# A change to a kernel

A Trainium2 kernel in raw Bass. Each change is traced through the code before it is run; then its result is given, and at the end why.

## The inputs

From the reference program:

~~~python
D_MODEL = 1024
BATCH = 1
SEQ = 512
DEPTH = 1
HG_HEADS = 8
HG_DK = 128
HG_DV = D_MODEL // HG_HEADS
HG_CHUNK = 64
RET_HEADS = 8
RET_DV = D_MODEL // RET_HEADS
RET_DK = RET_DV // 2
RET_CHUNK = 128
ROPE_BASE = 10000.0
EPS = 1e-6
HG_Q = HG_HEADS * HG_DK
HG_V = HG_HEADS * HG_DV
RET_Q = RET_HEADS * RET_DK
RET_V = RET_HEADS * RET_DV
SPLITS = [HG_Q, HG_Q, HG_V, HG_V, RET_Q, RET_Q, RET_V, RET_V, D_MODEL, D_MODEL]
D_IN = sum(SPLITS)
DEPTH_2 = 2
N_A_LAYERS = DEPTH_2 // 2
N_B_LAYERS = DEPTH_2 - N_A_LAYERS
CONV_WIDTH = 31
HEAD_DIM = 64
N_HEADS = D_MODEL // HEAD_DIM
N_KV_HEADS = N_HEADS // 4
GROUP = N_HEADS // N_KV_HEADS
WINDOW = 128
BLOCK = 128
N_BUCKETS = 32
MAX_DISTANCE = 128
D_FF = -(-8 * D_MODEL // (3 * 256)) * 256
NEG_INF = -1e30
_drawn_inputs = setup_inputs
def setup_inputs(seed=0):
    out = dict(first_inputs(seed))
    for name, value in second_inputs(seed + 1).items():
        if name != "x":
            out[name + "_2"] = value
    return out
def setup_inputs(seed=0):
    import zlib
    import numpy as np
    out = dict(_drawn_inputs(seed))
    spreads = {}
    factors = {'norm_g': 3.268,
     'b_ada': 3.12,
     'hg_lb_logits': 7.003,
     'hg_norm_g': 8.0,
     'ret_norm_g': 8.0,
     'conv_b_pw1_2': 3.627,
     'conv_ln_b_2': 3.868,
     'norm_kv_2': 4.274,
     'sinks_2': 8.0}
    for name, (base, spread) in spreads.items():
        noise = np.random.default_rng([zlib.crc32(name.encode()), seed]).standard_normal(out[name].shape)
        drawn = base * np.exp(spread * noise) if base else spread * noise
        out[name] = __import__('jax').numpy.asarray(drawn.astype(out[name].dtype))
    for name, factor in factors.items():
        out[name] = (out[name] * factor).astype(out[name].dtype)
    return out
~~~

## The kernel

This version passes the check below. Parts that the changes do not touch are left out, as marked.

~~~python
from contextlib import ExitStack
import numpy as np
import concourse.bass as bass
from concourse import mybir
F32 = mybir.dt.float32
F32R = mybir.dt.float32r
I32 = mybir.dt.int32
ACT = mybir.ActivationFunctionType
ALU = mybir.AluOpType
AX_X = mybir.AxisListType.X
P = 128
T = 512
D = 1024
KC = D // P
# ... lines 15 to 22 left out
ROT_HALF = RET_DK // 2
TAPS = 31
# ... lines 25 to 27 left out
AH = 16
KVH = 4
HD = 64
BAND = 256
REACH = 383
NEG = -1e30
ADA_CHUNKS = 2 * KC
# ... lines 35 to 47 left out
        for part, n in enumerate(FF_PARTS):
# ... lines 49 to 55 left out
START, QUADS = phase_starts()
VEC = {}
# ... lines 58 to 62 left out
    VEC[_name] = _at
    _at += _n
VECS = _at
# ... lines 66 to 69 left out
LAST_LOW = 2
class Steps:
    def __init__(self, eng, sem):
        self.eng, self.sem = eng, sem
        self.base, self.local, self.i, self.per = 0, 0, None, 0
    def enter(self, i, per):
        self.base, self.local, self.i, self.per = self.base + self.local, 0, i, per
    def leave(self, trips):
        assert self.local == self.per, (self.local, self.per)
        self.base, self.local, self.i, self.per = self.base + trips * self.per, 0, None, 0
    def mark(self, ins):
        ins.then_inc(self.sem, 1)
        self.local += 1
        return self.local
    def wait(self, local=None):
        v = self.base + (self.local if local is None else local)
        self.eng.wait_ge(self.sem, v if self.i is None else self.i * self.per + v)
    def done(self, ins):
        self.mark(ins)
        self.wait()
def program(nc, weights, ada_in, c_in, xT, vec_in, sinks_in, rel_in, ret_tab, lvl_in, eye_in, tri_in, hot_in, ident_in,
            rel_scratch, outT):
    ctx = ExitStack()
    with ctx:
        def sb(name, shape, dt=F32, where=ctx):
            return where.enter_context(nc.sbuf_tensor(name, shape, dt))
        def sem(name):
            return ctx.enter_context(nc.semaphore(name))
# ... lines 98 to 105 left out
        x0 = sb("x0", [P, KC, T], where=xa_mem)
        xa_mem.close()
        xa_hi = sb("xa_hi", [P, KC, T], F32R)
        xa_lo = sb("xa_lo", [P, KC, T], F32R)
        vec = sb("vec", [P, VECS])
        ones = sb("ones", [P, P])
        ident = sb("ident", [P, P])
# ... lines 113 to 118 stand in the diff
        rstd = sb("rstd", [P, T])
        hbuf = sb("hbuf", [P, 4, T])
        sink = sb("sink", [P, AH])
        sink_neg = sb("sink_neg", [P, AH])
        row_min = sb("row_min", [P, 2, NT])
        row_all = sb("row_all", [P, 2, NT])
        row_sum = sb("row_sum", [P, 2, NT])
# ... lines 126 to 134 left out
        mix_gain = sb("mix_gain", [P, KC], where=first)
# ... lines 136 to 138 left out
        ada_w = sb("ada_w", [P, ADA_CHUNKS, D], where=ada_mem)
        c_wide = sb("c_wide", [P, 2, D], where=ada_mem)
# ... lines 141 to 166 left out
        bias = sb("bias", [P, AH, BAND], where=second)
# ... lines 168 to 183 left out
        qT = sb("qT", [P, 2, T], where=attn_mem)
        scores = sb("scores", [P, 2, NT, BAND], where=attn_mem)
        pT = sb("pT", [P, 2, 2 * NT - 1, P], where=attn_mem)
        attn_mem.close()
        end_mem = ExitStack()
        y = sb("y", [P, KC, T], where=end_mem)
        end_mem.close()
        second.close()
        gps = ctx.enter_context(nc.psum_tensor("gps", [P, SLOTS, T], F32))
        aps = ctx.enter_context(nc.psum_tensor("aps", [P, 4, T], F32))
        raw_in = [sem(f"raw_in{j}") for j in range(SLOTS)]
        hi_ready = [sem(f"hi_ready{j}") for j in range(SLOTS)]
        lo_ready = [sem(f"lo_ready{j}") for j in range(SLOTS)]
        tile_done = [sem(f"tile_done{j}") for j in range(SLOTS)]
        evicted = [sem(f"evicted{j}") for j in range(SLOTS)]
        bank_full = [sem(f"bank_full{b}") for b in range(4)]
        taken = [sem(f"taken{b}") for b in range(4)]
        act_own = sem("act_own")
        dve_own = sem("dve_own")
        consts_in = sem("consts_in")
        vec_loaded = sem("vec_loaded")
        c_loaded = sem("c_loaded")
        ada_loaded = [sem(f"ada_loaded{n}") for n in range(KC)]
        c_wide_ready = sem("c_wide_ready")
        x_in = [sem(f"x_in{n}") for n in range(2)]
        tabs_in = sem("tabs_in")
        res_in = sem("res_in")
        hot_in_sem = sem("hot_in_sem")
# ... lines 212 to 218 stand in the diff
        second_ready = sem("second_ready")
        both_ready = sem("both_ready")
        sum_done = sem("sum_done")
        rstd_ready = sem("rstd_ready")
        h_ready = sem("h_ready")
        xh_ready = sem("xh_ready")
        x_ready = sem("x_ready")
# ... lines 226 to 272 left out
        def vcol(name, c=0):
            return vec[:, VEC[name] + c:VEC[name] + c + 1]
        def vdyn(name, c):
            return vec[:, bass.ds(c + VEC[name], 1)]
# ... lines 277 to 292 left out
        X_MIX, X_CONV_IN, X_PW2, X_FF0, X_KV, X_Q, X_FF1 = range(7)
        U_LV = (0, 15)
        U_SC = (7, 22)
        U_AV = ((11, 12), (26, 27))
        U_NORM = ((13, 14), (28, 29))
        USES = (8, 8, 7, 7)
        block = ctx.enter_context(nc.Block())
        @block.sync
        def _(sp):
# ... lines 302 to 315 stand in the diff
            sp.dma_start(eye_mask[:], eye_in).then_inc(consts_in, 16)
            sp.dma_start(tri[:], tri_in).then_inc(consts_in, 16)
            sp.dma_start(sink[:], sinks_in.to_broadcast([P, AH])).then_inc(consts_in, 16)
            with sp.Fori(1, QUADS) as i:
                for j in range(SLOTS):
                    sp.wait_ge(lo_ready[j], i + 1)
                    load(i, j)
            for c in range(KC):
                sp.wait_ge(y_ready, c + 1)
                sp.dma_start(outT[c * P:(c + 1) * P, :], y[:, c, :]).then_inc(out_done, 16)
            sp.wait_ge(out_done, 16 * KC)
        @block.gpsimd
        def _(pool):
            TT = nc.gpsimd.tensor_tensor
            for j in range(SLOTS):
                pool.sem_inc(lo_ready[j], 1)
# ... lines 332 to 342 stand in the diff
                        w_low(p * (PAIR_CHUNKS // SLOTS) + (START["pairs"] + c // SLOTS), c % SLOTS)
            for c in range(FIRST_LOW):
                pool.wait_ge(m_hi, c + 1)
                TT(xa_lo[:, c, :], mixed[:, c, :], xa_hi[:, c, :].bitcast(F32), ALU.subtract).then_inc(m_lo, 1)
            w_low(START["w_out"], 3)
            with pool.Fori(START["w_out"] + 1, START["pw1"]) as i:
                for j in range(SLOTS):
                    w_low(i, j)
            for j in range(3):
                w_low(START["pw1"], j)
            def low(m):
                pool.wait_ge(glu_high, m + 1)
                TT(glu_lo[:, m % 2, :], glu[:, DVE_CONV + m, :], glu_hi[:, m % 2, :].bitcast(F32), ALU.subtract)\
                    .then_inc(glu_low, 1)
            pool.wait_ge(both_ready, 1)
            w_low(START["pw1"], 3)
            with pool.Fori(START["pw1"] + 1, START["pw2"]) as i:
                for j in range(SLOTS):
                    w_low(i, j)
            low(0)
            w_low(START["pw2"], 0)
            w_low(START["pw2"], 1)
            low(1)
            w_low(START["pw2"], 2)
            low(2)
            total = hbuf[:, 3, :]
            for n, c in enumerate(range(1, KC - 1)):
# ... lines 370 to 375 left out
                TT(total, conv[:, 0, :] if n == 0 else total, conv[:, c, :], ALU.add).then_inc(conv_sum, 1)
            w_low(START["pw2"], 3)
            with pool.Fori(START["pw2"] + 1, QUADS) as i:
                for j in range(SLOTS):
                    w_low(i, j)
        @block.scalar
        def _(act):
            own = Steps(act, act_own)
            def w_high(I, j):
                act.wait_ge(raw_in[j], I * 16 + 16)
                act.wait_ge(tile_done[j], I + 1)
                nc.scalar.copy(w_hi[:, j, :], w_raw[:, j, :]).then_inc(hi_ready[j], 1)
            def ahead(I, j):
                if not isinstance(I, int) or I * SLOTS + j + 3 < QUADS * SLOTS:
                    w_high(I + (j + 3) // SLOTS, (j + 3) % SLOTS)
            def full(I, j):
                act.wait_ge(tile_done[j], I + 2)
                return gps[:, j, :]
# ... lines 394 to 396 left out
                if c >= 2:
                    act.wait_ge(sum_done, SUMS[n] - KC + c - 1)
                nc.scalar.activation(sq[:, c % 2, :], src, ACT.Square).then_inc(sq_ready, 1)
            def rms_finish(n):
                act.wait_ge(sum_done, SUMS[n])
                own.done(nc.scalar.activation(lnv[:], aps[:, 0, :], ACT.Ln, bias=eps_col[:], scale=1.0 / D))
# ... lines 403 to 416 stand in the diff
            act.wait_ge(made, 1)
            rms_finish(RMS_MIX)
# ... lines 419 to 429 stand in the diff
                def chunk(c):
                    ahead(at(c), c % SLOTS)
                    return full(at(c), c % SLOTS)
                def bank(u):
                    act.wait_ge(bank_full[u % 4], p * USES[u % 4] + (u // 4 + 1))
                    return aps[:, u % 4, :]
                def decays(e):
                    act.wait_ge(exps_ready, p * 2 + (e + 1))
                    nc.scalar.activation(kt[:], kt[:], ACT.Exp)
                    nc.scalar.activation(hbuf[:, 0, :], hbuf[:, 0, :], ACT.Exp)
                    nc.scalar.activation(hbuf[:, 1, :], cum[:, e, :], ACT.Exp).then_inc(decay_ready, 1)
                def far_scores(e):
                    u = U_LV[e] + 5
                    nc.scalar.copy(at_h[:, P:T], bank(u)[:, 0:3 * P]).then_inc(taken[u % 4], 1)
                    b = bank(u + 1)
                    nc.scalar.copy(at_h[:, T + 2 * P:2 * T], b[:, 0:2 * P])
                    nc.scalar.copy(at_h[:, 2 * T + 3 * P:3 * T], b[:, 2 * P:3 * P]).then_inc(taken[(u + 1) % 4], 1)
                def head_square(e, r):
                    nc.scalar.activation(hbuf[:, 2 + r, :], bank(U_AV[e][r]), ACT.Square).then_inc(osq_ready, 1)
                def head_rstd(e):
# ... lines 450 to 456 left out
                    for r, dst in enumerate((lnv, rstd)):
                        u = U_NORM[e][r]
                        act.wait_ge(taken[u % 4], p * USES[u % 4] + (u // 4 + 2))
                        nc.scalar.activation(dst[:], dst[:], ACT.Exp, scale=-0.5).then_inc(hnorm, 1)
                for e in range(2):
                    nc.scalar.activation(forget[:, e, :], chunk(e), ACT.Sigmoid).then_inc(evicted[e], 1)
                act.wait_ge(gates_used, p * 4 + 1)
                for e in range(2):
                    nc.scalar.activation(sq[:, e, :], chunk(2 + e), ACT.Sigmoid).then_inc(q_sig, 1)
# ... lines 466 to 480 left out
                for n in range(2):
                    b = full(at(6 + n), 2 + n)
                    nc.scalar.copy(rqk[:, n, :], b)
                    for r in range(0, P, ROT_HALF):
                        o = r ^ ROT_HALF
                        last = nc.scalar.copy(unit[o:o + ROT_HALF, n, :], b[r:r + ROT_HALF, :])
                    last.then_inc(evicted[2 + n], 1)
# ... lines 488 to 494 left out
                def gate_product(c, e, first):
                    b = chunk(c) if c < PAIR_CHUNKS - 1 else full(at(c), c % SLOTS)
                    if first:
# ... lines 498 to 500 left out
                        nc.scalar.activation(sq[:, e, :], b, ACT.Sigmoid).then_inc(gate_sig, 1)
                    else:
                        act.wait_ge(evicted[(c - 2) % SLOTS], at(c - 2) + 2)
                        nc.scalar.activation(sq[:, e, :], b, ACT.Sigmoid).then_inc(evicted[c % SLOTS], 1)
# ... lines 505 to 523 left out
            act.dma_start(res[:], xT.rearrange("(k p) t -> p k t", p=P)).then_inc(res_in, 16)
            for c in range(KC):
                if c in (0, KC - 1):
                    act.wait_ge(mixed_ready, 2 * PAIRS + (0 if c == 0 else 1))
                nc.scalar.copy(xa_hi[:, c, :], mixed[:, c, :]).then_inc(m_hi, 1)
# ... lines 529 to 531 left out
            nc.scalar.copy(tap_hi[:], taps[:, :, DVE_CONV:]).then_inc(taps_high, 1)
# ... lines 533 to 549 left out
            nc.scalar.activation(sq[:, 0, :], lnv[:], ACT.Exp, scale=-1.0).then_inc(rstd_ready, 1)
# ... lines 551 to 553 left out
            nc.scalar.activation(sq[:, 0, :], lnv[:], ACT.Exp, scale=-0.5).then_inc(second_ready, 1)
            act.wait_ge(rel_copied, 2)
            act.dma_start(rel_scratch, rel_rows[:, None, :].to_broadcast([AH, P, REACH + 1])).then_inc(rel_out, 16)
            def diagonals(m, groups):
                hi, lo = ((diag_hi, diag_lo), (turn_hi, turn_lo))[m % 2]
                for g in groups:
                    for k in range(g * TAP_GROUP, min((g + 1) * TAP_GROUP, TAPS)):
                        nc.scalar.mul(hi[:, k, :], ident[:], tap_hi[:, k, m:m + 1].bitcast(F32))
                        last = nc.scalar.mul(lo[:, k, :], ident[:], tap_lo[:, k, m:m + 1].bitcast(F32))
                    last.then_inc(diag_ready, 1)
            def split_high(m):
                c = DVE_CONV + m
                act.wait_ge(evicted[2 * (c % 2)], START["pw1"] + c // 2 + 2)
                nc.scalar.copy(glu_hi[:, m % 2, :], glu[:, c, :]).then_inc(glu_high, 1)
            nc.scalar.preload_act_table(ACT.Sigmoid)
            act.wait_ge(taps_ready, 1)
            for c in range(KC):
# ... lines 571 to 576 left out
                nc.scalar.activation(conv[:, c, :], conv[:, c, :], ACT.Sigmoid, bias=vcol("b_pw1", c + KC)).then_inc(sig_ready, 1)
                if c == DVE_CONV:
                    act.wait_ge(rel_out, 16)
                    band = bass.AP(rel_scratch.tensor, P - 1, [[REACH, P], [P * (REACH + 1), AH], [1, BAND]])
                    act.dma_start(bias[:], band).then_inc(bias_in, 16)
# ... lines 582 to 600 left out
            for c in range(KC):
                act.wait_ge(h_ready, KC + c + 1)
                nc.scalar.activation(conv[:, c, :], hbuf[:, c % 4, :], ACT.Silu, bias=vcol("ln_b", c))
                nc.scalar.activation(xa_hi[:, c, :], hbuf[:, c % 4, :], ACT.Silu, bias=vcol("ln_b", c))\
                  .then_inc(xh_ready, 1)
# ... lines 606 to 608 left out
            def ffn(layer, hidden, n_next, gain=None, dst=None):
                for part, n in enumerate(FF_PARTS):
                    f0 = layer * FF_CHUNKS + sum(FF_PARTS[:part])
                    with act.Fori(0, n // 2) as i:
                        I = i + START[f"up{layer}{part}"]
                        for m in range(2):
# ... lines 615 to 619 left out
                            nc.scalar.copy(hidden[:, bass.ds(i * 2 + m, 1), :], hbuf[:, 2 * m:2 * m + 1, :]).then_inc(ff_hi, 1)
# ... lines 621 to 626 left out
            I = START["kv"]
# ... lines 628 to 650 left out
            def attention_high(c):
                act.wait_ge(o_full, c + 1)
                nc.scalar.copy(xb_hi[:, c, :], gps[:, c % SLOTS, :]).then_inc(o_hi, 1)
            def attention_exp(c):
                for e in range(2):
                    hh = 2 * c + e
                    for n in range(NT):
                        s = scores[:, e, n, P if n == 0 else 0:BAND]
                        act.wait_ge(min_ready, NT * hh + n + 1)
                        nc.scalar.activation(s, s, ACT.Exp, bias=row_min[:, e, n:n + 1], scale=-1.0,
                                             accum_out=row_sum[:, e, n:n + 1])
# ... lines 662 to 677 left out
        def _(dve):
            own = Steps(dve, dve_own)
            TT, TS, STT = nc.vector.tensor_tensor, nc.vector.tensor_scalar, nc.vector.scalar_tensor_tensor
# ... lines 681 to 690 left out
            def x_build(src, gain, hi, lo):
                dve.wait_ge(rstd_ready, RMS_LN + 1)
                def h(c):
                    STT(hbuf[:, c % 4, :], src[:, c, :], gain(c), rstd[:], ALU.mult, ALU.mult).then_inc(h_ready, 1)
                for c in range(3):
                    h(c)
                for c in range(KC):
                    dve.wait_ge(xh_ready, KC * X_PW2 + c + 1)
                    TT(lo[:, c, :], src[:, c, :], hi[:, c, :].bitcast(F32), ALU.subtract).then_inc(x_ready, 1)
                    if c + 3 < KC:
                        h(c + 3)
            def gain_low(b, c, gain, hi, lo):
                dve.wait_ge(xh_ready, KC * b + c + 1)
                STT(lo[:, c, :], res[:, c, :], gain(c), hi[:, c, :].bitcast(F32), ALU.mult, ALU.subtract).then_inc(x_ready, 1)
            nc.vector.memset(ones[:], 1.0)
            nc.vector.memset(eps_col[:], EPS).then_inc(made, 1)
            own.done(nc.vector.memset(reset[:], 1.0))
            own.done(nc.vector.memset(reset[:, :].rearrange("p (t s) -> p t s", s=P)[:, :, 0:1], 0.0))
            own.done(nc.vector.memset(at_h[:], 0.0))
            dve.wait_ge(vec_loaded, 16)
            l0, l1 = (vec[:, VEC[n]:VEC[n] + KC] for n in ("lb0", "lb1"))
            own.done(TT(lbt[:, 2, :], l0, l1, ALU.max))
            TT(lbt[:, 0, :], l0, lbt[:, 2, :], ALU.subtract)
# ... lines 714 to 747 stand in the diff
            own.done(nc.vector.reciprocal(lbt[:, 1, :], lbt[:, 0, :]))
            own.done(TT(lower[:], lbt[:, 2, :], lbt[:, 1, :], ALU.mult))
            own.done(TS(one_minus[:], lower[:], -1.0, 1.0, ALU.mult, ALU.add))
            with dve.Fori(0, PAIRS) as p:
                own.enter(p, PAIR_STEPS)
                def at(c):
                    return p * (PAIR_CHUNKS // SLOTS) + (START["pairs"] + c // SLOTS)
                def chunk(c):
                    return full(at(c), c % SLOTS)
                def was_evicted(c):
                    dve.wait_ge(evicted[c % SLOTS], at(c) + 2)
                def bank(u):
                    dve.wait_ge(bank_full[u % 4], p * USES[u % 4] + (u // 4 + 1))
                    return aps[:, u % 4, :]
                def was_taken(u):
                    dve.wait_ge(taken[u % 4], p * USES[u % 4] + (u // 4 + 2))
                def exponents(e):
                    x = cum[:, e, :]
                    for level in range(LEVELS):
                        left, right, mid = halves(x, level)
                        to_left, to_right, _ = halves(kt[:, level, :], level)
                        TT(to_left, mid, left, ALU.subtract)
                        TT(to_right, right, mid, ALU.subtract)
                    tiles = x.rearrange("p (t s) -> p t s", s=P)
                    TT(hbuf[:, 0, :].rearrange("p (t s) -> p t s", s=P),
                       tiles[:, :, P - 1:P].to_broadcast([P, NT, P]), tiles, ALU.subtract).then_inc(exps_ready, 1)
                def decayed(e):
# ... lines 775 to 784 left out
                    own.wait()
# ... lines 786 to 823 left out
                def normalize(e, r, dst):
                    u = U_AV[e][r]
                    dve.wait_ge(hnorm, p * 4 + (2 * e + r + 1))
                    TT(dst, aps[:, u % 4, :], (lnv, rstd)[r][:], ALU.mult).then_inc(taken[u % 4], 1)
# ... lines 828 to 840 left out
                own.wait()
                own.done(TS(key[:], forget[:], -1.0, 1.0, ALU.mult, ALU.add))
                TS(forget[:], forget[:], TINY, None, ALU.max).then_inc(f_ready, 1)
                for e in range(2):
                    dve.wait_ge(q_sig, p * 2 + (e + 1))
                    TT(q[:, e, :], gps[:, 2 + e, :], sq[:, e, :], ALU.mult).then_inc(evicted[2 + e], 1)
# ... lines 847 to 849 left out
                own.wait()
                exponents(0)
                for e in range(2):
                    c = GATE_CHUNKS[e]
                    dve.wait_ge(raw_in[c % SLOTS], at(c) * 16 + 16)
                    own.done(nc.vector.tensor_tensor_reduce(
                        hbuf[:, 2:4, :].rearrange("p e t -> p (e t)"), w_raw[:, c % SLOTS, :], silu_c, op0=ALU.mult, op1=ALU.add,
                        scale=1.0, scalar=0.0, accum_out=gate_sum[:, e:e + 1]))
# ... lines 858 to 869 left out
                for n in range(2):
# ... lines 871 to 873 left out
                    TT(rqk[:, n, :], rqk[:, n, :], unit[:, n, :], ALU.add).then_inc(rot_ready, 1)
# ... lines 875 to 899 left out
                TT(mixed[:, bass.ds(p * 2, 1), :], gates[:, 0:1, :], gates[:, 2:3, :], ALU.add).then_inc(mixed_ready, 1)
# ... lines 901 to 907 left out
                TT(mixed[:, bass.ds(p * 2 + 1, 1), :], gates[:, 1:2, :], gates[:, 3:4, :], ALU.add).then_inc(mixed_ready, 1)
                own.leave(PAIRS)
            dve.wait_ge(m_lo, FIRST_LOW)
            for c in range(FIRST_LOW, KC):
                dve.wait_ge(m_hi, c + 1)
                dve.wait_ge(mixed_ready, 2 * PAIRS + 1)
                TT(xa_lo[:, c, :], mixed[:, c, :], xa_hi[:, c, :].bitcast(F32), ALU.subtract).then_inc(m_lo, 1)
# ... lines 915 to 918 left out
            TT(tap_lo[:], taps[:, :, DVE_CONV:], tap_hi[:].bitcast(F32), ALU.subtract).then_inc(taps_ready, 1)
# ... lines 920 to 987 left out
            def gate(c, I, j, scaled_at):
                dve.wait_ge(sig_ready, c + 1)
                own.wait(scaled_at)
                STT(glu[:, c, PAD:], gps[:, j, :], vcol("b_pw1", c), conv[:, c, :], ALU.add, ALU.mult).then_inc(evicted[j], 1)
# ... lines 992 to 1004 left out
            for c in range(KC):
                STT(conv[:, c, :], aps[:, 1, :], -1.0 / D, conv[:, c, :], ALU.mult, ALU.add).then_inc(center_done, 1)
            dve.wait_ge(center_done, KC)
            dve.wait_ge(x_ready, KC * X_PW2)
# ... lines 1009 to 1011 left out
            def ffn(layer, hidden_hi, hidden_lo, norm, n_next, build=None):
                dve.wait_ge(rstd_ready, norm + 1)
                for part, n in enumerate(FF_PARTS):
                    f0 = layer * FF_CHUNKS + sum(FF_PARTS[:part])
                    with dve.Fori(0, n // 2) as i:
                        I = i + START[f"up{layer}{part}"]
                        for m in range(2):
# ... lines 1019 to 1026 left out
                            TT(hidden_lo[:, bass.ds(i * 2 + m, 1), :], hbuf[:, 2 * m:2 * m + 1, :],
                               hidden_hi[:, bass.ds(i * 2 + m, 1), :].bitcast(F32), ALU.subtract).then_inc(ff_lo, 1)
                    if part < len(FF_PARTS) - 1:
                        with dve.Fori(0, KC // SLOTS) as i:
                            for j in range(SLOTS):
                                r = res[:, bass.ds(i * SLOTS + j, 1), :]
                                full(i + START[f"down{layer}{part}"], j)
                                TT(r, gps[:, j:j + 1, :], r, ALU.add).then_inc(evicted[j], 1)
# ... lines 1035 to 1046 left out
            def attention_min(c):
                for e in range(2):
                    hh = 2 * c + e
                    dve.wait_ge(s_full, hh + 1)
                    for n in range(NT):
                        k = slice(P if n == 0 else 0, BAND)
                        o = (n % 2) * BAND
                        nc.vector.tensor_tensor_reduce(
                            scores[:, e, n, k], aps[:, 2 * e + n // 2, o + k.start:o + k.stop], bias[:, hh, k],
                            op0=ALU.add, op1=ALU.min, scale=1.0, scalar=sink_neg[:, hh:hh + 1],
                            accum_out=row_min[:, e, n:n + 1]).then_inc(min_ready, 1)
# ... lines 1058 to 1066 left out
            def attention_low(c):
                dve.wait_ge(o_hi, c + 1)
                TT(xb_lo[:, c, :], gps[:, c % SLOTS, :], xb_hi[:, c, :].bitcast(F32), ALU.subtract).then_inc(o_lo, 1)
# ... lines 1070 to 1083 left out
            for c in range(KC):
                STT(y[:, c, :], res[:, c, :], vcol("norm_final", c), rstd[:], ALU.mult, ALU.mult).then_inc(y_ready, 1)
        @block.tensor
        def _(pe):
            mm = nc.tensor.matmul
# ... lines 1089 to 1093 left out
            def dense(I, j, x, blocks=KC, operand=None, part=None):
                k0, k1 = part or (0, blocks)
                if k0 == 0:
                    ready(I, j)
                for k in range(k0, k1):
                    if operand is not None:
                        operand(k)
                    w = slice(k * P, (k + 1) * P)
                    mm(gps[:, j, :], w_hi[:, j, w], x[0][:, k, :], start=k == 0, stop=False)
                    mm(gps[:, j, :], w_hi[:, j, w], x[1][:, k, :], start=False, stop=False)
                    last = mm(gps[:, j, :], w_lo[:, j, w], x[0][:, k, :], start=False, stop=k == blocks - 1)
                if k1 == blocks:
                    last.then_inc(tile_done[j], 1)
            def dense_behind(I, j, x, high, low):
# ... lines 1108 to 1113 left out
                for k in range(KC):
                    low(k)
                    last = mm(gps[:, j, :], w_hi[:, j, k * P:(k + 1) * P], x[1][:, k, :], start=False, stop=k == KC - 1)
                last.then_inc(tile_done[j], 1)
            def dense_tokens(I, j, x):
                ready(I, j)
                ready(I, j + 1)
                for t in range(NT):
                    tok = slice(t * P, (t + 1) * P)
                    out = gps[:, j + t // 2, 2 * (t % 2) * P:2 * (t % 2 + 1) * P]
                    for k in range(KC):
                        w = slice(k * P, (k + 1) * P)
                        wh, wl = w_hi[:, j:j + 2, w], w_lo[:, j:j + 2, w]
                        mm(out, x[0][:, k, tok], wh, start=k == 0, stop=False)
                        mm(out, x[1][:, k, tok], wh, start=False, stop=False)
                        last = mm(out, x[0][:, k, tok], wl, start=False, stop=k == KC - 1)
                last.then_inc(tile_done[j + 1], 1)
            def sum_squares(n, c):
                pe.wait_ge(sq_ready, KC * n + c + 1)
                mm(aps[:, 0, :], ones[:], sq[:, c % 2, :], start=c == 0, stop=c == KC - 1).then_inc(sum_done, 1)
            def sum_running(n, double=False, columns=False):
                pe.wait_ge(sq_used, USED[n] + KC - 2)
                pe.wait_ge(sq_ready, KC * n + KC)
                mm(aps[:, 0, :], ones[:], lnv[:], start=True, stop=False)
                last = mm(aps[:, 0, :], ones[:], sq[:, 1, :], start=False, stop=True)
                if double:
                    mm(aps[:, 1, :], ones[:], hbuf[:, 2, :], start=True, stop=False)
                    last = mm(aps[:, 1, :], ones[:], hbuf[:, 1, :], start=False, stop=True)
                if columns:
                    for t in range(NT):
                        tok = slice(t * P, (t + 1) * P)
                        mm(aps[:, 2, t:t + 1], lnv[:, tok], ones[:, 0:1], start=True, stop=False)
                        last = mm(aps[:, 2, t:t + 1], sq[:, 1, tok], ones[:, 0:1], start=False, stop=True)
                last.then_inc(sum_done, 1)
            def x_wait(b):
                return lambda k: pe.wait_ge(x_ready, KC * b + k + 1)
            xa, xb = (xa_hi, xa_lo), (xb_hi, xb_lo)
# ... lines 1151 to 1161 stand in the diff
                def feature(c):
                    dense(at(c), c % SLOTS, xa)
                def bank(u):
                    pe.wait_ge(taken[u % 4], p * USES[u % 4] + (u // 4 + 1))
                    return aps[:, u % 4, :]
                def was_taken(u):
                    pe.wait_ge(taken[u % 4], p * USES[u % 4] + (u // 4 + 2))
                def hgrn_levels(e):
                    u = U_LV[e]
                    for n, levels in enumerate(LEVEL_BANKS):
# ... lines 1172 to 1174 left out
                        for m, level in enumerate(levels):
                            for t in range(NT):
                                h = P // 2
                                o = m * T // 2 + t * h
                                last = mm(b[:, o:o + h], kt[:, level, t * P:(t + 1) * P], qt[:, level, t * h:(t + 1) * h],
                                          start=True, stop=True)
                        last.then_inc(bank_full[(u + n) % 4], 1)
                def hgrn_rest(e):
                    u = U_LV[e] + len(LEVEL_BANKS)
                    b = bank(u)
                    for t in range(NT):
                        s = slice(t * P, (t + 1) * P)
                        last = mm(b[:, s], key[:, e, s], q[:, e, s], start=True, stop=True)
                    last.then_inc(bank_full[u % 4], 1)
# ... lines 1189 to 1203 left out
                def attend(e, r):
# ... lines 1205 to 1216 left out
                    for j in range(NT):
                        last = mm(b[:, j * P:], val[:, j, r, e * P:(e + 1) * P], at_x[:, j * (T + P):(j + 1) * T],
                                  start=j == 0, stop=j == NT - 1)
                    last.then_inc(bank_full[u % 4], 1)
                def head_sum(e, r):
                    u = U_NORM[e][r]
                    pe.wait_ge(osq_ready, p * 4 + (2 * e + r + 1))
                    mm(bank(u), ones[:], hbuf[:, 2 + r, :], start=True, stop=True).then_inc(bank_full[u % 4], 1)
# ... lines 1225 to 1265 left out
            def layer_then(phase, quads, x, operand, between):
                I = START[phase]
# ... lines 1268 to 1274 left out
            dense_behind(START["w_out"], 0, xa, lambda k: pe.wait_ge(m_hi, k + 1), lambda k: pe.wait_ge(m_lo, k + 1))
# ... lines 1276 to 1278 left out
            mm(aps[0:AH, 3, 0:REACH + 1], rel[:], hot[:], start=True, stop=True).then_inc(rel_full, 1)
            layer_then("pw1", KC // 2, xb, x_wait(X_CONV_IN), lambda: sum_running(RMS_FIRST, double=True))
            for m in range(PE_CONV):
# ... lines 1282 to 1284 left out
                for k in range(TAPS):
# ... lines 1286 to 1290 left out
                    last = mm(out, lo[:, k, :], glu_hi[:, m % 2, src], start=False, stop=k == TAPS - 1)
                last.then_inc(conv_full, 1)
# ... lines 1293 to 1295 left out
            mm(aps[:, 1, :], ones[:], conv[:, KC - 1, :], start=False, stop=True).then_inc(mean_done, 1)
            for c in range(KC):
                sum_squares(RMS_LN, c)
            dense_behind(START["pw2"], 0, xa, lambda k: pe.wait_ge(xh_ready, KC * X_PW2 + k + 1), x_wait(X_PW2))
            layer("pw2", xa, first=1)
            def ffn(layer_n, b, norm, x, hidden):
                for part, n in enumerate(FF_PARTS):
                    f0 = layer_n * FF_CHUNKS + sum(FF_PARTS[:part])
                    up = f"up{layer_n}{part}"
                    if part == 0:
                        layer_then(up, n // 2, x, x_wait(b), lambda: sum_running(norm))
# ... lines 1307 to 1319 left out
            I = START["kv"]
            for j in range(2):
                dense(I, j, xb, operand=x_wait(X_KV) if j == 0 else None)
# ... lines 1323 to 1325 left out
            def band_scores(c):
# ... lines 1327 to 1329 left out
                for n in range(NT):
                    k0 = max(n - 1, 0) * P
                    o = (n % 2) * BAND + (P if n == 0 else 0)
                    for e in range(2):
                        rows = slice(e * HD, (e + 1) * HD)
                        last = mm(aps[:, 2 * e + n // 2, o:(n % 2 + 1) * BAND], qT[rows, c % 2, n * P:(n + 1) * P],
                                  kT[rows, c // 4, k0:(n + 1) * P], start=True, stop=True)
                        if n == NT - 1:
                            last.then_inc(s_full, 1)
            def band_probs(c, e):
                pe.wait_ge(p_ready, 2 * c + e + 1)
                for x in range(2 * NT - 1):
                    n, half = (x + 1) // 2, (x + 1) % 2
                    last = nc.tensor.transpose(aps[:, 2 * e + x // 4, (x % 4) * P:(x % 4 + 1) * P],
                                               scores[:, e, n, half * P:(half + 1) * P], ident[:])
                last.then_inc(pt_full, 1)
            def band_values(c):
                pe.wait_ge(pt_ready, 2 * c + 2)
                for n in range(NT):
                    tiles = [(n, 0)] if n == 0 else [(n - 1, 2 * n - 1), (n, 2 * n)]
                    for m, (kb, x) in enumerate(tiles):
                        for e in range(2):
                            g = 2 * (c // 4) + e
                            last = mm(gps[e * HD:(e + 1) * HD, c % SLOTS, n * P:(n + 1) * P], vtok[:, kb, g * HD:(g + 1) * HD],
                                      pT[:, e, x, :], start=m == 0, stop=m == len(tiles) - 1)
                last.then_inc(o_full, 1)
            def queries(c, k0=0, k1=KC):
                if k0 == 0 and c >= SLOTS:
                    pe.wait_ge(o_lo, c - SLOTS + 1)
                dense(START["q"] + c // SLOTS, c % SLOTS, xa, operand=x_wait(X_Q) if c == 0 else None, part=(k0, k1))
            def out_part(j, k0, k1):
                if k0 == 0:
                    pe.wait_ge(o_lo, SLOTS + j + 1)
                dense(START["w_o"], j, xb, operand=lambda k: pe.wait_ge(o_lo, k + 1), part=(k0, k1))
# ... lines 1364 to 1399 left out
def chunk(w):
    blocks = w.shape[0] // P
    out = np.zeros((P, KC * P), np.float32)
    out[:, :blocks * P] = w.reshape(blocks, P, P).transpose(1, 0, 2).reshape(P, blocks * P)
    return out
# ... lines 1405 to 1407 left out
def weight_stream(w_ada, w_in, w_out, pw1, pw2, w_kv, w_q, w_o, up, down):
# ... lines 1409 to 1418 left out
    for p in range(PAIRS):
# ... lines 1420 to 1422 left out
        out += [turned(w_ada, 2 * KC + a), turned(w_ada, 2 * KC + b)] + tokens(w_in, rv + a)
# ... lines 1424 to 1436 left out
        f = 0
        for n in FF_PARTS:
            for c in range(f, f + n):
                out += [cols(up[layer], c), cols(up[layer], FF_CHUNKS + c)]
            out += [cols(down[layer][f * P:(f + n) * P], c) for c in range(KC)]
            f += n
# ... lines 1443 to 1450 stand in the diff
    ang = (np.arange(T, dtype=np.float32)[:, None] * inv[None, :]).astype(np.float32)
    cos, sin = (np.tile(f(ang.astype(np.float64)).T, (2, 1)) for f in (np.cos, np.sin))
    sin[:ROT_HALF] *= -1.0
    tab = np.zeros((PAIRS, P, 4, T))
    t = np.arange(T)
    for h in range(HEADS):
        rows = slice((h % 2) * RET_DK, (h % 2 + 1) * RET_DK)
# ... lines 1458 to 1461 left out
    lvl = np.zeros((P, LEVELS, P // 2), np.int32)
# ... lines 1463 to 1468 left out
    tri = (np.arange(T)[None, :] >= np.arange(P)[:, None]).astype(np.float32)
    hot = np.zeros((33, REACH + 1), np.float32)
# ... lines 1471 to 1481 left out
def kernel(**inputs):
# ... lines 1483 to 1505 left out
    aps = {k: nc.dram_tensor(f"{k}_dram", v.shape, mybir.dt.from_np(v.dtype), kind="ExternalInput").ap()
# ... lines 1507 to 1512 left out
~~~

## The check

Each version is built for the chip and then run in the instruction-level simulator with its race detector on. The run must end, and the outputs must be finite and agree with the reference within bounds. A version can fail by a data race, a semaphore race, a deadlock, NaN or inf, wrong values, a read of memory that it has not written, or a refusal by the build. The simulator fills memory that was never written with NaN and refuses most reads of bytes that still belong to an earlier tile.

## Change 1, to the kernel above

~~~diff
--- before.py
+++ after.py
@@ -113,6 +113,7 @@
         eps_col = sb("eps_col", [P, 1])
         mod = sb("mod", [P, 3 * KC])
         conv_gain = sb("conv_gain", [P, KC])
+        c_col = sb("c_col", [P, 2, KC])
         r_col = sb("r_col", [P, 2, NT])
         sq = sb("sq", [P, 2, T])
         lnv = sb("lnv", [P, T])
@@ -212,7 +213,9 @@
         made = sem("made")
         lb_shift = sem("lb_shift")
         lb_exp = sem("lb_exp")
-        mod_ready = sem("mod_ready")
+        c_sig = sem("c_sig")
+        c_col_ready = sem("c_col_ready")
+        shift_full = sem("shift_full")
         sq_ready = sem("sq_ready")
         sq_used = sem("sq_used")
         double_ready = sem("double_ready")
@@ -302,14 +305,14 @@
             def load(I, j):
                 sp.dma_start(w_raw[:, j, :], weights[bass.ds(I * SLOTS + j, 1)].rearrange("a p c -> p (a c)"))\
                   .then_inc(raw_in[j], 16)
-            for c in range(KC):
-                if c < 2:
-                    k = slice(c * KC // 2, (c + 1) * KC // 2)
-                    sp.dma_start(x0[:, k, :], xT.rearrange("(k p) t -> p k t", p=P)[:, k, :]).then_inc(x_in[c], 16)
+            for c in range(2):
+                k = slice(c * KC // 2, (c + 1) * KC // 2)
+                sp.dma_start(x0[:, k, :], xT.rearrange("(k p) t -> p k t", p=P)[:, k, :]).then_inc(x_in[c], 16)
+            for c in range(KC):
                 sp.dma_start(ada_w[:, 2 * c:2 * c + 2, :], ada_in[2 * c:2 * c + 2].rearrange("c p k -> p c k"))\
                   .then_inc(ada_loaded[c], 16)
-                if 2 <= c < 5:
-                    load(0, c - 2)
+                if c in (2, 4, 6):
+                    load(0, c // 2 - 1)
             load(0, 3)
             sp.dma_start(ident[:], ident_in).then_inc(consts_in, 16)
             sp.dma_start(lvl_mask[:], lvl_in.rearrange("p (l c) -> p l c", l=LEVELS)).then_inc(consts_in, 16)
@@ -332,11 +335,8 @@
             def w_low(I, j):
                 pool.wait_ge(hi_ready[j], I + 1)
                 TT(w_lo[:, j, :], w_raw[:, j, :], w_hi[:, j, :].bitcast(F32), ALU.subtract).then_inc(lo_ready[j], 1)
-            for c in range(KC - LAST_LOW):
-                if c < 3:
-                    w_low(0, c)
-                pool.wait_ge(xh_ready, c + 1)
-                TT(xa_lo[:, c, :], hbuf[:, c % 4, :], xa_hi[:, c, :].bitcast(F32), ALU.subtract).then_inc(x_ready, 1)
+            for c in range(3):
+                w_low(0, c)
             with pool.Fori(0, PAIRS) as p:
                 for c in range(SLOTS - 1, PAIR_CHUNKS + SLOTS - 1):
                     if c not in GATE_CHUNKS:
@@ -403,14 +403,16 @@
                 nc.scalar.activation(rstd[:], lnv[:], ACT.Exp, scale=-0.5).then_inc(rstd_ready, 1)
             def gain_high(dst, c, gain):
                 nc.scalar.mul(dst[:, c, :], res[:, c, :], gain(c)).then_inc(xh_ready, 1)
+            act.dma_start(vec[:], vec_in).then_inc(vec_loaded, 16)
             act.dma_start(c_wide[:, 0, :], c_in.to_broadcast([P, D])).then_inc(c_loaded, 16)
-            act.dma_start(vec[:], vec_in).then_inc(vec_loaded, 16)
             nc.scalar.preload_act_table(ACT.Sigmoid)
+            act.wait_ge(vec_loaded, 16)
+            nc.scalar.activation(c_col[:, 1, :], vec[:, VEC["c"]:VEC["c"] + KC], ACT.Sigmoid).then_inc(c_sig, 1)
             for c in range(KC):
                 if c % (KC // 2) == 0:
                     act.wait_ge(x_in[c // (KC // 2)], 16)
                 rms_square(RMS_MIX, c, x0[:, c, :])
-                if c == KC // 2 - 1:
+                if c == 1:
                     act.wait_ge(c_loaded, 16)
                     nc.scalar.activation(c_wide[:, 1, :], c_wide[:, 0, :], ACT.Sigmoid).then_inc(c_wide_ready, 1)
             tables()
@@ -419,11 +421,13 @@
             act.wait_ge(lb_shift, 1)
             nc.scalar.activation(lbt[:, 2:4, :], lbt[:, 0:2, :], ACT.Exp).then_inc(lb_exp, 1)
             for c in range(KC):
-                if c < 3:
-                    w_high(0, c)
+                if c in (0, 4, 6):
+                    w_high(0, max(0, c // 2 - 1))
+                act.wait_ge(shift_full, c + 1)
+                own.mark(nc.scalar.activation(mod[:, c:c + 1], aps[:, 1, c:c + 1], ACT.Identity, bias=vcol("b_ada", c)))
                 act.wait_ge(h_ready, c + 1)
-                own.done(nc.scalar.activation(hbuf[:, c % 4, :], hbuf[:, c % 4, :], ACT.Identity, bias=mod[:, c:c + 1]))
-                nc.scalar.copy(xa_hi[:, c, :], hbuf[:, c % 4, :]).then_inc(xh_ready, 1)
+                own.wait()
+                nc.scalar.activation(xa_hi[:, c, :], hbuf[:, c % 4, :], ACT.Identity, bias=mod[:, c:c + 1]).then_inc(xh_ready, 1)
             with act.Fori(0, PAIRS) as p:
                 def at(c):
                     return p * (PAIR_CHUNKS // SLOTS) + (START["pairs"] + c // SLOTS)
@@ -714,34 +718,36 @@
             TT(lbt[:, 1, :], l1, lbt[:, 2, :], ALU.subtract).then_inc(lb_shift, 1)
             own.done(TT(conv_gain[:], vec[:, VEC["final_g"]:VEC["final_g"] + KC], vec[:, VEC["norm_mix"]:VEC["norm_mix"] + KC],
                         ALU.mult))
+            dve.wait_ge(c_sig, 1)
+            TT(c_col[:, 0, :], vec[:, VEC["c"]:VEC["c"] + KC], c_col[:, 1, :], ALU.mult).then_inc(c_col_ready, 1)
             dve.wait_ge(c_wide_ready, 1)
             own.done(TT(c_wide[:, 0, :], c_wide[:, 0, :], c_wide[:, 1, :], ALU.mult))
             def modulation(c):
                 dve.wait_ge(ada_loaded[c], 16)
-                for n, col in ((2 * c, KC + c), (2 * c + 1, c)):
-                    own.mark(nc.vector.tensor_tensor_reduce(
-                        ada_w[:, n, :], ada_w[:, n, :], c_wide[:, 0, :], op0=ALU.mult, op1=ALU.add, scale=1.0,
-                        scalar=vcol("b_ada", col), accum_out=mod[:, col:col + 1]))
-                own.wait()
-                own.mark(STT(mix_gain[:, c:c + 1], mod[:, KC + c:KC + c + 1], 1.0, vcol("norm_g", c), ALU.add, ALU.mult))
+                col = KC + c
+                own.done(nc.vector.tensor_tensor_reduce(
+                    ada_w[:, 2 * c, :], ada_w[:, 2 * c, :], c_wide[:, 0, :], op0=ALU.mult, op1=ALU.add, scale=1.0,
+                    scalar=vcol("b_ada", col), accum_out=mod[:, col:col + 1]))
+                own.mark(STT(mix_gain[:, c:c + 1], mod[:, col:col + 1], 1.0, vcol("norm_g", c), ALU.add, ALU.mult))
+                return own.local
             def scaled_input(c):
                 if c == 0:
                     dve.wait_ge(rstd_ready, RMS_MIX + 1)
-                if c >= 4:
-                    dve.wait_ge(x_ready, c - 3)
-                own.wait()
+                own.wait(gain_at[c])
                 STT(hbuf[:, c % 4, :], x0[:, c, :], mix_gain[:, c:c + 1], rstd[:], ALU.mult, ALU.mult).then_inc(h_ready, 1)
             def input_low(c):
                 dve.wait_ge(xh_ready, c + 1)
-                dve.wait_ge(x_ready, c)
-                TT(xa_lo[:, c, :], hbuf[:, c % 4, :], xa_hi[:, c, :].bitcast(F32), ALU.subtract).then_inc(x_ready, 1)
-            for c in range(KC):
-                modulation(c)
-                if c >= 2:
-                    for n in range(0, 3) if c == 2 else (c,):
-                        scaled_input(n)
-            for c in range(KC - LAST_LOW, KC):
+                STT(xa_lo[:, c, :], hbuf[:, c % 4, :], mod[:, c:c + 1], xa_hi[:, c, :].bitcast(F32), ALU.add, ALU.subtract)\
+                    .then_inc(x_ready, 1)
+            gain_at = {c: modulation(c) for c in range(4)}
+            for c in range(3):
+                scaled_input(c)
+            for c in range(KC):
+                if c + 4 < KC:
+                    gain_at[c + 4] = modulation(c + 4)
                 input_low(c)
+                if c + 3 < KC:
+                    scaled_input(c + 3)
             own.done(nc.vector.tensor_copy(silu_c, c_wide[:, 0, :]))
             dve.wait_ge(lb_exp, 1)
             own.done(TT(lbt[:, 0, :], lbt[:, 2, :], lbt[:, 3, :], ALU.add))
@@ -1151,11 +1157,29 @@
             pe.wait_ge(made, 1)
             for c in range(KC):
                 sum_squares(RMS_MIX, c)
-            for k in range(KC - 3):
+            def shift(c):
+                pe.wait_ge(ada_loaded[c], 16)
+                for k in range(KC):
+                    last = mm(aps[:, 1, c:c + 1], ada_w[:, 2 * c + 1, k * P:(k + 1) * P], c_col[:, 0, k:k + 1],
+                              start=k == 0, stop=k == KC - 1)
+                last.then_inc(shift_full, 1)
+            def opening(c, k0, k1):
+                dense(START["pairs"], c, xa, operand=x_wait(X_MIX) if c == 0 else None, part=(k0, k1))
+            pe.wait_ge(c_col_ready, 1)
+            for c in range(5):
+                shift(c)
+            opening(0, 0, 2)
+            shift(5)
+            opening(0, 2, 4)
+            shift(6)
+            opening(1, 0, 4)
+            shift(7)
+            opening(0, 4, 5)
+            opening(1, 4, 5)
+            opening(2, 0, 5)
+            for k in range(5, KC):
                 for c in range(3):
-                    dense(START["pairs"], c, xa, operand=x_wait(X_MIX) if c == 0 else None, part=(k, k + 1))
-            for c in range(3):
-                dense(START["pairs"], c, xa, operand=x_wait(X_MIX) if c == 0 else None, part=(KC - 3, KC))
+                    opening(c, k, k + 1)
             def pair(p):
                 def at(c):
                     return p * (PAIR_CHUNKS // SLOTS) + (START["pairs"] + c // SLOTS)
@@ -1443,8 +1467,8 @@
     assert len(out) == QUADS * SLOTS
     return np.stack([chunk(w) for w in out])
 def ada_chunks(w_ada):
-    order = [n for c in range(KC) for n in (KC + c, c)]
-    return np.stack([np.ascontiguousarray(w_ada[:, c * P:(c + 1) * P].T) for c in order])
+    return np.stack([m for c in range(KC) for m in (np.ascontiguousarray(w_ada[:, (KC + c) * P:(KC + c + 1) * P].T),
+                                                    chunk(w_ada[:, c * P:(c + 1) * P]))])
 def shape_constants():
     lin = np.linspace(0.0, 1.0, RET_DK // 2, dtype=np.float32)
     inv = (np.float32(1.0) / np.power(np.float32(10000.0), lin)).astype(np.float32)
~~~

### Trace

1. The diff in order.
- New `c_col` [P,2,KC], 64 bytes per partition. `mod_ready` is replaced by `c_sig`, `c_col_ready`, `shift_full`.
- SP: x halves go first, then `ada_w` pairs, with raw loads after c=2,4,6.
- Pool: keeps `w_low(0,0..2)` and loses its `xa_lo` work.
- ACT: vec DMA goes first, sigmoid of the c columns, `w_high` at c=0,4,6, `mod[:,c]` from PSUM `aps[:,1,c]`, then `xa_hi` with a bias.
- DVE: makes `c_col[:,0]`, reduces only the scale half, makes all of `xa_lo`.
- PE: `shift(c)` into `aps` bank 1, with the opening products split by `opening`.
- Host: odd ada chunks now use `chunk(...)`.

2. Is the layout right? `chunk` gives [p, k*P+m] = w[k*P+p, m]. `shift` takes stationary `ada_w[:,2c+1,k*P:(k+1)*P]` and moving `c_col[:,0,k:k+1]`, so output m sums w[k*P+p, c*P+m]*silu(c)[k*P+p] over eight k. That is the shift column, provided `vec` holds c as [p,k]. Both forms are [128,1024], so the stack and the DMA shape agree. The even chunk is still transposed rows, as the DVE reduction needs.

3. `VEC["c"]` has its definition in lines 58 to 62, and its packing is also unprinted. The printed lines neither confirm nor refute it.

4. Constants: ACT waits `vec_loaded` 16, writes `c_col[:,1]` and raises `c_sig`. DVE waits for `vec_loaded` and `c_sig`, writes `c_col[:,0]` and raises `c_col_ready`. PE waits for 1. Each byte has a writer before its reader, and ACT's `vcol("b_ada", c)` read follows the same `vec_loaded` wait.

5. Accumulation: each shift column runs k=0 with start and k=7 with stop. The next column's start clears bank 1's written bits. The Trainium skill's PSUM page says only bits are cleared, not data; column 0 is finished before column 1 starts, so its value survives. The operands are fp32 in SBUF and the output fp32 in PSUM, with N=1, the form that `sum_running(columns=True)` has.

6. ACT by hand. c=0: `w_high(0, max(0,-1))` = slot 0, `shift_full` 1, mark mod[0], `h_ready` 1, `own.wait`, then `xa_hi[0]`. c=4: slot 1. c=6: slot 2. c=7: `shift_full` 8. One mark per trip replaces one `done` per trip, so the Steps base is unchanged. The bias read is covered by `own.wait()`.

7. DVE by hand. `gain_at` holds locals for 0..3; `modulation` waits on its reduction before the STT. Then `scaled_input(0..2)`. c=0: modulation(4), `input_low(0)` after `xh_ready` 1, `scaled_input(3)`. c=3: modulation(7), low(3), `scaled_input(6)` in hbuf slot 2, whose readers were ACT's copy of 2 (`xh_ready` 3 already met) and low(2), earlier on DVE. c=4: `scaled_input(7)` reuses slot 3 after `xh_ready` 4 and low(3). Does `input_low(c)` read hbuf stale? Its `xh_ready` follows ACT's `h_ready` wait, so the write is complete. `mod[:,c]` is ordered by ACT's own wait before `xh_ready`. The value (hbuf+mod)-xa_hi is the wanted low part.

8. Removed waits: `x_ready` once mixed Pool and DVE increments, so DVE waited on it. Now DVE alone increments it, eight times in order, and c+1 means low(c). The totals for `h_ready`, `xh_ready` and `x_ready` stay 8, so `KC * b` offsets hold.

9. Is there a cycle on PE? Past the `c_col_ready` wait, shift(0..4) need only DMAs. `opening(0,0,2)` needs `x_ready` 2 and slot 0's weights, hence shifts 0 and 1. shift(5) follows. `opening(0,2,4)` needs `x_ready` 4, within shifts 0..4. shift(6) follows. `opening(1,0,4)` needs slot 1 weights, from ACT at c=4 before it asks for `shift_full` 5. shift(7) follows. `opening(0,4,5)` needs `x_ready` 5; `opening(2,0,5)` needs slot 2, from ACT at c=6, which needs only shifts up to 5 for the earlier trips. No instruction waits on something behind it.

10. Opening coverage: slot 0 gets 0-2, 2-4, 4-5, 5, 6, 7; slot 1 gets 0-4, 4-5, 5..7; slot 2 gets 0-5, 5..7. Slots 1 and 2 have no operand wait, but each block follows a slot 0 block that waited for the same k. `tile_done` rises once per slot, at k1=8. The three open groups lie in separate gps banks.

11. Reuse of the `ada_w` bytes: PE now reads them too. DVE's work after the prologue follows `xh_ready` 8, which implies `shift_full` 8. ACT's `forget` write waits for `tile_done[0]`, later in PE order than shift(7). The pair loop's first write of bank 1 follows `x_ready` 8, which ACT's last bank 1 read precedes.

12. Is bank 1 shared at one time? After `shift_full` 1, ACT reads column 0, while PE may run shift(1), which waits only for `ada_loaded[1]`. The bytes are disjoint, columns 0 and 1. The skill's PSUM page warns that two engines in one bank and quadrant at once raise a collision, different addresses included, and asks for guarding by bank. No semaphore gives that here: columns 2..4 against shift(5) are equally free.

13. How near are they in time? Each pair of ada chunks is 1 MiB, about 3 µs of DMA, and a shift is eight one-column matmuls issued on its arrival. ACT's reads are single-column and brief. ACT's column 1 read follows `xa_hi[0]`, which needs `h_ready` 1, which DVE gives only after ada 3. So reads 1..3 fall after their own shifts, though the burst of shift(4) can land near them. Overlap is possible, neither forced nor excluded. No same-byte access is unordered.

14. Space grows by 64 bytes of SBUF and no PSUM. The total cannot be formed.

15. Weighing: values, counts, lifetimes and wait order all close. The riskiest new access is ACT's read of `aps[:, 1, c:c+1]` beside later shifts; `act.wait_ge(shift_full, c + 1)` closes the byte-level dependence but leaves the bank-level one open. If it fails, a bank conflict comes first, ahead of the unprinted `VEC["c"]`. Since the bytes never meet and the bursts are short and DMA-paced, a pass is forecast, with real doubt.

Verdict before the run: it passes the check (chance of passing: 62 in 100).

### Result

The version failed with a data race.

~~~text
PsumBankConflict: PSUM bank conflict (core 0): Activation READ(aps) and the earlier PE WRITE(aps) both use PSUM bank 5, partitions 0-31, and nothing orders them: the earlier instruction is PE instruction #32 and engine Activation is only synchronized with PE instructions through #16.
Prior Instruction I-4063 :  PE Matmult out=[dt.float32@aps_set+514:[[2048, 128], [1, 1]]] in=[dt.float32@c_col_set+7:[[16, 128], [1, 1]], dt.float32@ada_w_set+6016:[[16384, 128], [1, 128]]] start_tensor_calc=False stop_tensor_calc=True tile_size=(128, 128) tile_position=(0, 0)  update:S[shift_full]++1
Current Instruction I-330 : ACT Activation wait:S[shift_full]>=1 out=[dt.float32@mod_set:[[24, 128], [1, 1]]] in=[dt.float32@aps_set+512:[[2048, 128], [1, 1]], dt.float32@vec_set+8:[[424, 128], [1, 1]], 1, 0] func=ActivationFunctionType.Identity  update:S[act_own]++1
~~~

## Trying a fix

Step 12 found it: bank 5 is `aps` bank 1; Activation READ `aps_set+512` is column 0, PE #32, `aps_set+514`, ends `shift(2)`, and #16 ends `shift(0)`, after eight `sum_squares`. Each `shift` must wait for the preceding column's read, which `xh_ready` already marks.

~~~diff
--- before.py
+++ after.py
@@ -1160,4 +1160,6 @@
             def shift(c):
                 pe.wait_ge(ada_loaded[c], 16)
+                if c:
+                    pe.wait_ge(xh_ready, c)
                 for k in range(KC):
                     last = mm(aps[:, 1, c:c + 1], ada_w[:, 2 * c + 1, k * P:(k + 1) * P], c_col[:, 0, k:k + 1],
~~~

`xh_ready` at c follows ACT's `own.wait()` on read c-1, so `shift(c)` can no longer meet an earlier read. No cycle appears: `xa_hi[c-1]` needs `shift_full` c, already given, and `h_ready` c, which rests on `xh_ready` c-3 at most. Counts and space are unchanged. The remaining risk is a second fault behind the first, in the byte reuse of `ada_w` or unprinted packing; a pass is likely. Chance of passing: 83 in 100.

The patched version failed with a data race.

~~~text
RaceCondition: Single-core race (core 0)
WRITE(hbuf) without proper synchronization with prior op READ(hbuf) which is DVE instruction #45, but this WRITE is only synchronized with DVE instructions through #44.
Prior Instruction I-2096 : DVE TensorScalarPtr wait:S[xh_ready]>=4 out=[dt.float32r@xa_lo_set+1536:[[4096, 128], [1, 512]]] in=[dt.float32@hbuf_set+1536:[[2048, 128], [1, 512]], dt.float32@mod_set+3:[[24, 128], [1, 1]], dt.float32@xa_hi_set+1536:[[4096, 128], [1, 512]]] op0=AluOpType.add reverse0=False op1=AluOpType.subtract reverse1=False apply_transpose=False is_tensor_scalar_addr=False is_scalar_tensor_tensor=True is_tensor_tensor_scan=False negate_second_output=False  update:S[x_ready]++1
[cut]
~~~

### A second try, on top of the first

The bank conflict no longer shows; a hidden fault does. The prior READ, DVE #45, is `input_low(3)`: `xh_ready` 4, `hbuf_set+1536`, slot 3. The WRITE's text is cut, but the next write of slot 3 is `scaled_input(7)`. Counting each accumulating reduction as two instructions, #44 is the STT of `modulation(7)`, which `own.wait(gain_at[7])` covers. For 4, 5 and 6, the later `modulation` waits cover the earlier low; for 7 no modulation remains after `input_low(3)`. Step 7 called DVE order enough, and step 8 accepted the removed `x_ready` wait that set this off. The write needs completion of the low four columns back. Restoring that wait in `scaled_input` covers all four reuses; `own.done` on `silu_c` covers later ones.

~~~diff
--- before.py
+++ after.py
@@ -734,4 +734,6 @@
                 if c == 0:
                     dve.wait_ge(rstd_ready, RMS_MIX + 1)
+                if c >= 4:
+                    dve.wait_ge(x_ready, c - 3)
                 own.wait(gain_at[c])
                 STT(hbuf[:, c % 4, :], x0[:, c, :], mix_gain[:, c:c + 1], rstd[:], ALU.mult, ALU.mult).then_inc(h_ready, 1)
~~~

For column 7 the wait is for `x_ready` 4, which `input_low(3)` raises, so the slot 3 read is complete before the write. Only DVE raises `x_ready` here, and each awaited low stands earlier in its order, so neither a cycle nor a changed count arises. The remaining risk is a third fault in later byte reuse or unprinted packing; a pass is likely. Chance of passing: 84 in 100.

The patched version passed the check.

The first run after the `xh_ready` wait no longer reports the bank, and the last confirms both waits together; the `xh_ready` wait was run alone and met the `hbuf` race, the `x_ready` wait was not run alone, and the patched version was not run on a chip. The bank conflict is cured, and the order that the check asks for on `hbuf` is restored. PE gives up running `shift(c)` ahead of ACT: `xh_ready` waits for `xa_hi[c-1]` as well as the read. ACT's own mark on the read, `act_own`, would order less. The `x_ready` wait is needed only at 7.

## Why change 1 failed

The first rule is in the message and in the Trainium skill's PSUM page: order two engines by bank × quadrant, not by address. Before the change PE wrote no shift there; DVE's reductions made those columns of `mod`.

The second rule is in the second message: a write over bytes that an earlier instruction of the same engine reads needs proof that the read completed. Issue order between two compute instructions is not taken as that proof. Before the change `dve.wait_ge(x_ready, c - 3)` protected `hbuf`, whose reader was then Pool's subtraction for the columns reused; moving it to DVE did not make the wait superfluous at column 7.

Nothing in the failing version prevents the PSUM overlap on a chip, where the PSUM page reports `PSUM_COLLISION` and mostly wrong data for colliding readers. How often the two would meet was not measured. For `hbuf`, `scaled_input(6)` and `input_low(4)` stand between the read and the write in DVE's strict FIFO queue, so the runs do not show that a chip would meet the second fault.

The trace in hindsight. Step 12 found the first fault: "No semaphore gives that here". Step 13 then judged it by DMA pacing ("neither forced nor excluded"), and step 15 let "the bytes never meet" outweigh it. The assumption was that a conflict must coincide in time, but the check asks for order. Step 13 also placed reads 1 to 3 after their own shifts and passed over read 0, the one reported.

The printed code showed this: after `c_col_ready`, `shift(0)` to `shift(4)` wait for no ACT event, so even ACT's first read is unordered against the later four.

Step 7 closed the reuse of slots 2 and 3 alike by DVE order. Only slot 3 at column 7 failed; the other reuses have a `modulation` wait after the low that read their slot. Step 8 saw the `x_ready` wait go and asked who raises the semaphore, not what the wait protected.

Step 15's claim that "lifetimes and wait order all close" was therefore false. Its other doubt, the unprinted `VEC["c"]`, is not borne out: the patched version passes with the same `c_col` lines.

To carry over. When PE results for another engine are packed as columns of one PSUM bank, check that each read is ordered against every PE write to that bank and quadrant, later columns included. A semaphore for the column's own matmul orders only the writes up to that matmul. When a reader moves to the writer's engine, check that some wait still proves the read complete before its buffer is reused; a wait on a later compute instruction of that engine will do, as it does for columns 4 to 6.
